# A change to a kernel

A Trainium2 kernel in raw Bass. Each change is traced through the code before it is run; then its result is given, and at the end why.

## The inputs

From the reference program:

~~~python
D_MODEL = 1024
BATCH = 1
SEQ = 512
DEPTH = 1
DEC_BATCH = 8
DEC_SEQ = 1
PAST_LEN = 4096
PAGE_SIZE = 128
N_META = 16
MLA_HEADS = 8
Q_LORA = 384
KV_LORA = 256
NOPE_DIM = 64
ROPE_DIM = 32
V_DIM = 64
ROPE_THETA = 10000.0
Q_BLOCK = 128
RET_HEADS = 4
RET_DK = 128
RET_DV = 128
RET_CHUNK = 128
D_FF = 2816
CONV_W = 3
LN_EPS = 1e-5
RMS_EPS = 1e-6
ALPHA = (2 * DEPTH) ** 0.25
BETA = (8 * DEPTH) ** -0.25
IN_SIZES = (Q_LORA, KV_LORA, ROPE_DIM, RET_HEADS * RET_DK, RET_HEADS * RET_DK, RET_HEADS * RET_DV, RET_HEADS * RET_DV, D_MODEL, D_MODEL)
N_IN = Q_LORA + KV_LORA + ROPE_DIM + 2 * RET_HEADS * RET_DK + 2 * RET_HEADS * RET_DV + 2 * D_MODEL
kernel_name = 'mla_retention_convffn_hybrid_step'
~~~

The reference program's inputs, by name, type and shape:

~~~text
x_prompt: float32 [1, 512, 1024]
x_sample: float32 [8, 1, 1024]
cache_kv_latent: float32 [1, 320, 128, 256]
cache_k_rope: float32 [1, 320, 128, 32]
state_retention: float32 [1, 8, 4, 128, 128]
state_ffn_conv: float32 [1, 8, 2, 2816]
page_table: int32 [8, 32]
meta_tokens: float32 [16, 1024]
ln0_g: float32 [1024]
ln0_b: float32 [1024]
w_in: float32 [1, 1024, 4768]
q_norm_g: float32 [1, 384]
kv_norm_g: float32 [1, 256]
w_uq: float32 [1, 384, 8, 96]
w_uk: float32 [1, 256, 8, 64]
w_uv: float32 [1, 256, 8, 64]
ret_gn_g: float32 [1, 512]
w_attn_out: float32 [1, 512, 1024]
w_ret_out: float32 [1, 512, 1024]
w_o: float32 [1, 1024, 1024]
ln1_g: float32 [1, 1024]
ln1_b: float32 [1, 1024]
w_ffn_in: float32 [1, 1024, 5632]
conv_w: float32 [1, 3, 2816]
conv_b: float32 [1, 2816]
w_ffn_out: float32 [1, 2816, 1024]
ln2_g: float32 [1, 1024]
ln2_b: float32 [1, 1024]
~~~

## The kernel

This version passes the check below. Parts that the changes do not touch are left out, as marked.

~~~python
from contextlib import ExitStack, contextmanager
import numpy as np
import concourse.bass as bass
from concourse import mybir
ALU = mybir.AluOpType
ACT = mybir.ActivationFunctionType
F32 = mybir.dt.float32
F32R = mybir.dt.float32r
I32 = mybir.dt.int32
AX = mybir.AxisListType.X
P = 128
D = 1024
KT = D // P
SEQ, META, DEC = 512, 16, 8
COLS = DEC + META + SEQ
HALF = COLS // 2
T0 = DEC + META
# ... lines 18 to 22 left out
NT = 5
HEADS, NOPE, ROPE, VD = 8, 64, 32, 64
QD_ = NOPE + ROPE
QL, KVL = 384, 256
RH, RD = 4, 128
DFF = 2816
FT = DFF // P
PAGE, NPAGES = 128, 32
PAST = PAGE * NPAGES
NCH = 8
ALPHA = 2.0 ** 0.25
LN_EPS, RMS_EPS = 1e-5, 1e-6
SCALE = float(QD_) ** -0.5
# ... lines 36 to 45 left out
def shape_constants():
# ... lines 47 to 53 left out
    rc, rs = rope_rows(RD // 2)
# ... lines 55 to 94 left out
    def __init__(self, sem, step=1, start=0):
        self.sem, self.step, self.n, self.term, self.inside = sem, step, start, 0, False
# ... lines 97 to 99 left out
    def after(self, k=1):
        self.add(k)
        assert self.n > 0, f"a wait against zero: {self.sem}"
        return self.term + self.n * self.step
# ... lines 104 to 118 left out
def build(nc, ins, outs):
    ctx = ExitStack()
    with ctx:
# ... lines 122 to 139 left out
        AT = fixed("attn_T", [P, 4, COLS])
# ... lines 141 to 146 left out
        SMALL = fixed("small_consts", [P, 82])
        VT = fixed("vectors_T", [P, 9])
        CV = fixed("conv_T", [P, 88])
# ... lines 150 to 160 left out
        IDX = fixed("page_rows", [P, DEC, NCH + 1], I32)
# ... lines 162 to 179 left out
        (RR, HC, RQ, RK, RV, RG, SW, TP, RQD, KDEC, VTOK, KTOK0, VBLK, INT, IN0, RS, ST, OT, OC, OSQ,
         ORS), e1 = plan(
            e0, ("ret_rope", [P, 2, COLS]), ("ret_head", [P, RH, 2 * P + T0 + 8]), ("rq", [P, COLS]),
            ("rk", [P, COLS]), ("rv", [P, COLS]), ("rg", [P, COLS]), ("rot_swap", [P, COLS]),
            ("rot_tmp", [P, COLS]), ("rq_dec", [P, 4, P]), ("k_dec", [P, NT, P]), ("v_tok", [P, NT, P]),
            ("k_tok0", [P, P]), ("v_blocks", [P, DEC, P], F32R), ("inner", [P, 4, P]), ("inner0", [P, T0]),
# ... lines 186 to 189 left out
        (QN, MR, TQ, UQ, UK), e2 = plan(
            0, ("q_lat", [P, 3, COLS]), ("mla_rope", [P, COLS]), ("rope_tmp", [P, 2, COLS]), ("w_uq", [P, 3, 2, P]),
            ("w_uk", [P, 2, P]))
        (KTB, QT, CNT, EX), e3 = plan(e2, ("k_heads", [P, 2, COLS]), ("q_heads", [P, 2, COLS]), ("c_lat", [P, 2, COLS]),
                                      ("probs", [P, 2, 528]))
        assert e2 + 3 * 2 * COLS * 4 <= e0
        (PGA,), e4 = plan(e3, ("pages_c", [P, 6, 4, KVL]))
        (PTS, VB, RTT, CTX, QAB, PB, SSM, OL, SPART, OPART, QBD, QRP, KRT, KRO), e5 = plan(
            e4, ("probs_T", [P, 2, NT, P]), ("v_pair", [P, NT, P]), ("rope_T", [P, 4, NCH, 32]), ("c_tok0", [T0, KVL]),
            ("q_abs", [P, 2, DEC, HEADS]), ("p_sample", [P, 2, 36, HEADS]), ("sm", [P, 2, 48]),
            ("o_lat", [P, 2, HEADS, DEC]), ("score_parts", [P, 2, P]), ("out_parts", [P, KVL]),
            ("q_blocks", [P, 2, 9, 32]), ("q_spread", [P, DEC, 9, HEADS]), ("k_rope_T", [P, COLS]),
            ("k_rope_tok", [P, NT, ROPE]))
        assert e1 <= e5
        (UV, PGR, CTOK), _ = plan(e5, ("w_uv", [P, 2, 512]), ("pages_r", [P, 2, NPAGES, ROPE]), ("c_tok", [P, NT, KVL]))
        late = e5 + 4096
        (QSQ, RIN), _ = plan(late, ("lat_sq", [P, 3, COLS]), ("lat_rms", [P, COLS]))
        UQA = [at("w_uq_all0", e3 - 4224, [P, HEADS, P]), at("w_uq_all1", e4, [P, HEADS, P]),
               at("w_uq_all2", e4 + 5120 + 2560, [P, HEADS, P])]
        UKA = nc.alloc_sbuf_tensor_at("w_uk_all", [P, 2, 512], F32, offset=base + ab_off)
        UKT = nc.alloc_sbuf_tensor_at("w_uk_all_T", [P, 4, 2, P], F32, offset=base + ab_off + 4096)
        CT = nc.alloc_sbuf_tensor_at("pages_T", [P, 4, 8, NCH, 32], F32, offset=base)
        assert NCH * 1024 * 4 <= 2 * KT * COLS * 4
        def in_weights(kind, par, j):
            off = 2 * KT * COLS * 4 + (2 * kind + par) * 8 * SLOT_W * 4 + j * 4 * KVL * 4
            return nc.alloc_sbuf_tensor_at(f"pages_c_w{kind}{par}{j}", [P, 4, KVL], F32, offset=base + off)
# ... lines 216 to 218 left out
        def page(b, c):
            return HOMES[(b * NCH + c) % NH_PG]
# ... lines 221 to 239 left out
        PS = ctx.enter_context(nc.psum_tensor("PS", [P, 8, 512], F32))
        def pair(p, lo=0, hi=P):
            return PS[lo:hi, 2 * p:2 * p + 2, 0:HALF]
        def live_pair(p):
            return PS[:, 2 * p:2 * p + 2, 0:LHALF]
        def two(ap):
            return ap.rearrange("p (a b) -> p a b", a=2)
        def head_space(hh, lo, n, rows=P):
            return PS[0:rows, 4 + 2 * hh:6 + 2 * hh, :].rearrange("p a b -> p (a b)")[:, lo:lo + n]
        def score_width(t):
            return META + P * t if t else META
# ... lines 251 to 258 left out
        names = ("consts_landed consts2_landed vectors_T_ready stats_ready std_ready "
# ... lines 260 to 263 left out
                 "q_full q_taken pair_copied k_full v_full "
                 "tok_full at_full scores_full nmax_ready exp_ready "
# ... lines 266 to 268 left out
                 "o_parts lat_turned s_full s_bank_free mx_ready mx_turned dg_ready "
                 "mx_spread exp_s sum_spread rs_ready pv_chunk pv_full olat_ready "
# ... lines 271 to 278 left out
        S = sems
# ... lines 280 to 295 left out
        N_F2 = N_F1O + 8
        N_F2O = N_F2 + FFN_TILES[1]
# ... lines 298 to 305 stand in the diff
            q = 4 * P * 4
            in_wh = 2 * KT * COLS * 4 + 16384 + 8192 * buf(N_F1 + 1)
# ... lines 308 to 349 left out
        def _(sp):
# ... lines 351 to 364 left out
            sp.dma_start(XK[DEC:T0, 0, :], ins["meta_tokens"]).then_inc(s_x[0], 16)
# ... lines 366 to 374 left out
            sp.dma_start(SMALL[:], consts["small"].ap()).then_inc(c2, 16)
# ... lines 376 to 418 left out
            def head_weights(p):
# ... lines 420 to 425 left out
                sp.dma_start(UK[:], w_uk[:, :, bass.ds(p * P, P)]).then_inc(hw, 16)
# ... lines 427 to 435 left out
            for p in range(1, 4):
                sp.wait_ge(S["v_full"], p)
                head_weights(p)
                if p == 1:
                    sp.wait_ge(S["tok_out_ready"], 2)
                    store(outs[2][0, 0, 0:META, :], CTX[DEC:T0, :])
                    store(outs[2][0, 0, META:, :].rearrange("(t p) c -> p t c", p=P), CTOK[:, 1:NT, :])
                    store(outs[6][0, :, 0, :], CTX[0:DEC, :])
                    store(outs[3][0, 0, 0:META, :], KRO[DEC:T0, 0, :])
# ... lines 445 to 449 left out
            sp.wait_ge(S["q_taken"], 8)
# ... lines 451 to 509 left out
        def _(pool):
            lat_rows = ins["cache_kv_latent"][0].rearrange("n (q r) c -> (n q) (r c)", q=32)
            rope_rows = ins["cache_k_rope"][0].rearrange("n (q r) c -> (n q) (r c)", q=4)
            def chunk(b, c):
# ... lines 514 to 516 left out
                ).then_inc(s_pg[(b * NCH + c) % NH_PG], 16)
# ... lines 518 to 547 left out
        def _(act):
# ... lines 549 to 606 left out
            def swap(scale):
                for lo in (0, 64):
                    ins_ = nc.scalar.activation(two(SW[lo:lo + 64, :]), pair(0, 64 - lo, 128 - lo), ACT.Copy,
                                                scale=scale)
                ins_.then_inc(S["swap_ready"], 1)
            def centred():
                act.wait_ge(fa[2].sem, fa[2].after())
                nc.scalar.activation(two(OC[:]), pair(2), ACT.Copy)
                nc.scalar.activation(two(OSQ[:]), pair(2), ACT.Square).then_inc(S["sq_ready"], 1)
            def deviation():
                act.wait_ge(fa[3].sem, fa[3].after())
                nc.scalar.activation(two(ORS[:]), pair(3), ACT.Sqrt, bias=EPS[:, 0:1]).then_inc(S["sd_ready"], 1)
# ... lines 619 to 622 left out
            def ret_head(prev, n_next):
# ... lines 624 to 632 left out
                nc.scalar.activation(two(RV[:]), pair(1), ACT.Copy).then_inc(s_free[1], 1)
# ... lines 634 to 643 left out
                nc.scalar.activation(two(RG[:]), pair(1), ACT.Silu).then_inc(S["g_ready"], 1)
# ... lines 645 to 652 left out
            nc.scalar.activation(two(QN[:, 0, :]), pair(0), ACT.Copy).then_inc(s_free[0], 1)
            sample_rows_back()
            act.wait_ge(done.sem, done.after())
            nc.scalar.activation(two(QN[:, 1, :]), pair(1), ACT.Copy).then_inc(s_free[1], 1)
# ... lines 657 to 662 left out
            nc.scalar.activation(two(QN[:, 2, :]), pair(0), ACT.Copy).then_inc(s_free[0], 1)
# ... lines 664 to 668 left out
            nc.scalar.activation(two(RIN[:]), pair(2), ACT.Sqrt, bias=EPS[:, 1:2], scale=1.0 / QL
                                 ).then_inc(S["lat_sd"], 1)
            act.wait_ge(fa[0].sem, fa[0].after())
            nc.scalar.activation(two(CNT[:, 0, :]), pair(0), ACT.Copy).then_inc(s_free[0], 1)
            act.wait_ge(done.sem, done.after())
            nc.scalar.activation(two(CNT[:, 1, :]), pair(1), ACT.Copy).then_inc(chain.sem, 1)
            act.wait_ge(s_free[0], 4)
            act.wait_ge(chain.sem, chain.after())
            nc.scalar.activation(QSQ[:, 0:2, :], CNT[:], ACT.Square).then_inc(S["lat_sq"], 1)
# ... lines 678 to 681 left out
            nc.scalar.activation(two(QSQ[:, 2, :]), pair(1), ACT.Sqrt, bias=EPS[:, 1:2], scale=1.0 / KVL
# ... lines 683 to 686 left out
            q_full, k_full, v_full = Count(S["q_full"]), Count(S["k_full"]), Count(S["v_full"])
# ... lines 688 to 695 left out
            def normalise(s):
# ... lines 697 to 700 left out
                nc.scalar.activation(EX[0:r, hh, 0:w], EX[0:r, hh, 0:w], ACT.Copy, scale=SMX[0:r, at_ + 7:at_ + 8]
                                     ).then_inc(S["probs_ready"], 1)
            def probs_back(s):
# ... lines 704 to 709 left out
                nc.scalar.activation(PTS[0:META, hh, 0, 0:r], head_space(hh, 0, r, META), ACT.Copy
# ... lines 711 to 721 left out
            def clear_blocks():
                nc.scalar.activation(QBD[:].rearrange("p a k c -> p (a k c)").rearrange("p (a c) -> p a c", a=9),
                                     IDENT[:, 0:64].unsqueeze(1).to_broadcast([P, 9, 64]), ACT.Copy, scale=0.0
                                     ).then_inc(chain.sem, 1)
            def spread_query():
                act.wait_ge(spread.sem, spread.after())
                for ct in range(2):
                    nc.scalar.activation(QRP[:, :, 4 * ct:4 * ct + 4, :].rearrange("p b g h -> p g b h"),
                                         PS[:, 1, :].rearrange("p (g a b h) -> p g a b h", g=4, a=2, b=DEC)[:, :, ct],
# ... lines 731 to 734 left out
            def stage_query(b):
                for a in range(4):
                    g = slice(32 * a, 32 * a + 32)
                    last = nc.scalar.activation(QBD[g, b % 2, :, HEADS * a:HEADS * (a + 1)], QRP[g, b], ACT.Copy)
                last.then_inc(S["q_staged"], 1)
            def exp_sample(par, part):
                if part == 0:
                    act.wait_ge(mxs.sem, mxs.after())
                    nc.scalar.activation(SSM[:, par, 40:48], PS[:, 1, 392:400], ACT.Copy, scale=-SCALE
                                         ).then_inc(chain.sem, 1)
                    act.wait_ge(chain.sem, chain.after())
                for h in range(4 * part, 4 * part + 4):
                    last = nc.scalar.activation(PB[:, par, 0:33, h],
                                                PS[:, 1, 0:264].rearrange("p (k h) -> p h k", h=HEADS)[:, h],
                                                ACT.Exp, scale=SCALE, bias=SSM[:, par, 40 + h:41 + h],
# ... lines 750 to 754 left out
                nc.scalar.activation(SPART[:].rearrange("p a c -> p (a c)"), PS[:, 0, 0:2 * P], ACT.Copy
                                     ).then_inc(S["parts_back"], 1)
# ... lines 757 to 763 stand in the diff
                nc.scalar.activation(X2H[:, k], XT[:, k], ACT.Copy).then_inc(S["x2_hi"], 1)
# ... lines 765 to 781 stand in the diff
                for hh in range(2):
                    act.wait_ge(q_full.sem, q_full.after())
# ... lines 784 to 794 stand in the diff
                    stage_query(0)
                for j in units(p, 1):
# ... lines 797 to 801 left out
                for j in units(p, 2):
                    sample_act(j)
# ... lines 804 to 809 stand in the diff
                        exps(s + 2)
                    for j in now[1:]:
# ... lines 812 to 819 stand in the diff
                    nc.scalar.activation(CTOK[:, 1:NT, :].rearrange("p (a b) c -> p a (b c)", a=2), PS[:, 4:6, :], ACT.Copy
                                         ).then_inc(S["tok_out_ready"], 1)
# ... lines 822 to 830 left out
            act.wait_ge(S["pv_chunk"], 50)
# ... lines 832 to 837 stand in the diff
            gates, m_added = Count(S["gate_full"]), Count(S["m_added"])
            def gate_back(n, m):
# ... lines 840 to 846 left out
                nc.scalar.activation(two(SG[:, m]), live_pair(GATE_PAIR[m]), ACT.Tanh, scale=0.5).then_inc(S["gate_ready"], 1)
            def merged_hi(jj):
                act.wait_ge(m_added.sem, m_added.after())
                nc.scalar.activation(MH[:, 2 * jj:2 * jj + 2, :], GWA[:], ACT.Copy, scale=0.5).then_inc(S["m_hi"], 1)
            act.wait_ge(S["out_stored"], 16 * 7)
            gate_back(N_MIX, 0)
            outputs_back(DEC - 1)
# ... lines 854 to 856 left out
            for jj in range(4):
# ... lines 858 to 862 left out
                if jj == 0:
                    act.wait_ge(S["rows_set"], 2)
                    for k in (slice(0, 2), slice(2, 4)):
                        nc.scalar.activation(AH[:, k], AT[:, k, DEAD:], ACT.Copy).then_inc(S["ab_hi"], 1)
# ... lines 867 to 903 left out
            def conv_start(m, f):
# ... lines 905 to 916 left out
                nc.scalar.activation(ACC[:, m, DEC:], AB[:, m, 0:LMETA + SEQ], ACT.Identity,
                                     scale=CV[:, bass.ds(f, 1)], bias=CV[:, bass.ds(f + 3 * FT, 1)])
                nc.scalar.activation(ACC[:, m, 0:DEC], PV[:, bass.ds(f, 1), 0:2 * DEC:2].rearrange("p a c -> p (a c)"),
                                     ACT.Identity, scale=CV[:, bass.ds(f, 1)], bias=CV[:, bass.ds(f + 3 * FT, 1)]
# ... lines 921 to 1023 left out
        def _(dve):
# ... lines 1025 to 1105 left out
            def rotate(dst, scale, s_out):
                dve.wait_ge(swap_ready.sem, swap_ready.after())
                V.tensor_tensor(TP[:], SW[:], RR[:, 1, :], ALU.mult)
                V.scalar_tensor_tensor(two(dst), pair(0), scale, two(RR[:, 0, :]), ALU.mult, ALU.mult).then_inc(chain.sem, 1)
# ... lines 1110 to 1114 left out
            def outputs_back(h):
                dve.wait_ge(fd[3].sem, fd[3].after())
                V.tensor_copy(OT[:, DEC:T0], PS[:, 7, DEC:T0])
                V.tensor_copy(OT[:, T0:], PS[:, 6, :])
                dve.wait_ge(fd[2].sem, fd[2].after())
                dve.wait_ge(state_landed.sem, state_landed.after())
                V.scalar_tensor_tensor(ST[:].rearrange("p (a b) v -> p a (b v)", a=2),
                                       ST[:].rearrange("p (a b) v -> p a (b v)", a=2), head_const(h, C_G1, 1),
                                       PS[:, 4:6, :], ALU.mult, ALU.add).then_inc(S["sn_ready"], 1)
# ... lines 1124 to 1138 left out
            def ret_head(h, prev):
# ... lines 1140 to 1153 left out
                V.tensor_scalar(KDEC[0:T0, 0, :], PS[0:T0, 6, 0:P], head_const(h, C_KD0, 1)[0:T0], None, ALU.mult)
# ... lines 1155 to 1161 left out
                V.tensor_tensor(RQD[:], RQ[:, T0:].rearrange("p (t c) -> p t c", t=4),
# ... lines 1163 to 1172 left out
                V.tensor_tensor(VBLK[0:96], VS[0:96, :].bitcast(F32).unsqueeze(1).to_broadcast([96, DEC, P]),
                                SMALL[0:96, 66:74].unsqueeze(2).to_broadcast([96, DEC, P]), ALU.mult)
# ... lines 1175 to 1180 left out
                V.tensor_tensor(IN0[0:T0, :], PS[0:T0, 6, 0:T0], head_const(h, 2 * P, T0)[0:T0], ALU.mult)
# ... lines 1182 to 1196 left out
            outputs_back(RH - 1)
            sample_back()
            V.scalar_tensor_tensor(IDX[:, :, 0:NCH], PTI[:].unsqueeze(2).to_broadcast([P, DEC, NCH]), 32.0,
                                   SMALL[:, 74:82].unsqueeze(1).to_broadcast([P, DEC, NCH]), ALU.mult, ALU.add)
            V.tensor_scalar(IDX[:, :, NCH], PTI[:], 4.0, SMALL[:, 24:25], ALU.mult, ALU.add).then_inc(S["idx_ready"], 1)
# ... lines 1202 to 1211 left out
            def rotated(p, j):
                dve.wait_ge(chain.sem, chain.after(0))
                V.tensor_tensor(two(TQ[R0, 0, :]), pair(p, 96, 128), two(MR[R1, :]), ALU.mult)
                V.tensor_tensor(two(TQ[R0, 1, :]), pair(p, 64, 96), two(MR[R0, :]), ALU.mult).then_inc(chain.sem, 1)
                dve.wait_ge(chain.sem, chain.after())
            rotated(1, 0)
            for j in range(2):
                V.tensor_tensor(KTB[R0, j, :], TQ[R0, 0, :], TQ[R0, 1, :], ALU.add).then_inc(chain.sem, 1)
                chain.add()
            dve.wait_ge(chain.sem, chain.after(0))
            V.tensor_scalar(KTB[R0], KTB[R0], SCALE, None, ALU.mult)
# ... lines 1223 to 1233 left out
            for j in range(2):
                last = V.scalar_tensor_tensor(CNT[:, j, :], CNT[:, j, :], VT[:, 3 + j:4 + j], QSQ[:, 2, :],
# ... lines 1236 to 1240 left out
            def turn_chunk(b, c):
                g = b * NCH + c
                dve.wait_ge(s_pg[g % NH_PG], 16 * (1 + g // NH_PG))
                if b:
                    dve.wait_ge(S["half_scored"], 2 * b - 1 + c // 4)
                V.transpose(CT[:, :, :, c, :].rearrange("p r k i -> p (r k) i"),
                            page(b, c).rearrange("p r (k j) -> p (r k) j", j=32)).then_inc(S["page_turned"], 1)
            scores, q_full = Count(S["scores_full"]), Count(S["q_full"])
            expd = Count(S["exp_ready"])
            def maxima(s):
# ... lines 1251 to 1253 left out
                n = P * (t - 1) + (META if t < NT - 1 else 0)
                if t:
                    V.tensor_tensor(head_space(hh, n, P), head_space(hh, n, P), CAUSAL, ALU.add).then_inc(chain.sem, 1)
                else:
                    V.tensor_tensor(head_space(hh, 0, META, r), head_space(hh, 0, META, r), SMALL[0:r, 0:META], ALU.add
# ... lines 1259 to 1270 left out
            sums = Count(S["sum_spread"])
            lat_turned = Count(S["lat_turned"])
# ... lines 1273 to 1277 left out
            def scores_back(par, b):
                dve.wait_ge(s_full.sem, s_full.after())
                new = PS[0:DEC, 1, 256:264]
                V.tensor_scalar(new, new, SMALL[0:DEC, b + 16:b + 17], None, ALU.add).then_inc(S["s_bank_free"], 1)
                dve.wait_ge(bank_free.sem, bank_free.after())
                V.reduce_max(SSM[:, par, 0:8], PS[:, 1, 0:264].rearrange("p (k h) -> p h k", h=HEADS), AX
# ... lines 1284 to 1290 left out
            def inv_sum(par):
                dve.wait_ge(sums.sem, sums.after())
# ... lines 1293 to 1300 stand in the diff
                dve.wait_ge(S["x2_hi"], q + 1)
                k = slice(2 * q, 2 * q + 2)
                V.tensor_tensor(X2L[:, k], XT[:, k], X2H[:, k].bitcast(F32), ALU.subtract).then_inc(S["x2_split"], 1)
            def sample_dve(j):
# ... lines 1305 to 1325 stand in the diff
                for j in units(p, 0):
                    sample_dve(j)
                for hh in range(2):
                    dve.wait_ge(q_full.sem, q_full.after())
                    if p or hh:
                        dve.wait_ge(S["q_taken"], 2 * p + hh)
                    rotated(2 + hh, hh)
                    V.tensor_tensor(QT[R0, hh, :], TQ[R0, 0, :], TQ[R0, 1, :], ALU.add).then_inc(S["q_taken"], 1)
                if p == 0:
                    dve.wait_ge(S["prep_full"], 3)
                    V.tensor_copy(CTX[:], PS[0:T0, 1, 0:KVL]).then_inc(S["prep_made"], 1)
                    V.tensor_copy(KR8[0:32, :], KRT[0:32, 0:DEC])
                    V.tensor_copy(CN8[:], CNT[:, :, 0:DEC])
                    dve.wait_ge(S["prep_full"], 4)
                    for ct in range(2):
                        for g in range(2):
                            last = V.tensor_copy(QAB[:, ct, :, 4 * g:4 * g + 4].rearrange("p b h -> p h b"),
                                                 PS[:, g, 64 + 32 * ct:96 + 32 * ct].rearrange("p (h b) -> p h b", h=4))
                    last.then_inc(S["prep_made"], 1)
                    for c in range(4):
                        turn_chunk(0, c)
# ... lines 1347 to 1349 left out
                    V.memset(PB[:, :, 33:36, :], 0.0).then_inc(S["rows_set"], 1)
                for j in units(p, 1):
                    sample_dve(j)
# ... lines 1353 to 1359 stand in the diff
                invert_sums(0)
                invert_sums(1)
# ... lines 1362 to 1373 left out
                if p == 0:
                    dve.wait_ge(S["tok_full"], 1)
                    V.tensor_copy(KRO[0:T0, 0, :], PS[0:T0, 7, P:P + ROPE])
# ... lines 1377 to 1380 left out
            heads = OPART[R0, 0:2 * HEADS * DEC].rearrange("p (a h b) -> p a h b", a=2, h=HEADS)
            for j, (rows_, turn_) in enumerate(((slice(96, 128), R1), (R0, R0))):
                V.tensor_tensor(heads[:, j], PS[rows_, 0, 0:HEADS * DEC].rearrange("p (h b) -> p h b", h=HEADS),
                                MR[turn_, 0:DEC].unsqueeze(1).to_broadcast([32, HEADS, DEC]), ALU.mult).then_inc(chain.sem, 1)
# ... lines 1385 to 1391 left out
                sample_dve(j)
            dve.wait_ge(S["pv_chunk"], 52)
# ... lines 1394 to 1401 stand in the diff
            lo(N_MIX + 1, 4)
            latent_out(1, DEC - 1)
            dve.wait_ge(S["s_full"], DEC + 1)
            for hh in range(2):
                last = V.tensor_copy(AT[64 * hh:64 * hh + 64, :, DEAD:DEAD + DEC],
# ... lines 1407 to 1411 left out
            def merge_back(n, m, dst):
# ... lines 1413 to 1418 left out
                V.scalar_tensor_tensor(two(dst[:, m]), two(SG[:, m]), 1.0, live_pair(MERGE_PAIR[m]), ALU.add, ALU.mult
# ... lines 1420 to 1428 left out
            for jj in range(4):
# ... lines 1430 to 1435 left out
                if jj == 0:
                    for j, k in enumerate((slice(0, 2), slice(2, 4))):
                        dve.wait_ge(S["ab_hi"], 2 + j)
                        V.tensor_tensor(AL[:, k], AT[:, k, DEAD:], AH[:, k].bitcast(F32), ALU.subtract
# ... lines 1440 to 1450 left out
            def o_back(j):
                dve.wait_ge(o_full.sem, o_full.after())
                c, n = (LIVE_A, j) if j < 8 else (LIVE_B, O_ORDER_B[j - 8])
                V.scalar_tensor_tensor(TT[:, n, c], XT[:, n, c], ALPHA, PS[:, O_BANK[j % 4], 0:c.stop - c.start],
# ... lines 1455 to 1543 left out
            for part, nf in enumerate(FFN_TILES):
# ... lines 1545 to 1554 left out
                def ffn_in_pair(i, next_a, next_b, between=None):
# ... lines 1556 to 1560 left out
                    for m in range(2):
# ... lines 1562 to 1566 left out
                        V.tensor_tensor(two(GL[:, m]), two(GL[:, m]), live_pair(2 + m), ALU.mult).then_inc(S["h_ready"], 1)
# ... lines 1568 to 1711 left out
        def _(pe):
# ... lines 1713 to 1727 left out
            def small(p, lhs, rhs, done):
                for half in range(2):
                    for i, (a, b) in enumerate(zip(lhs, rhs)):
                        last = T.matmul(PS[:, 2 * p + half, 0:HALF], a, b[:, half * HALF:(half + 1) * HALF],
                                        start=i == 0, stop=i == len(lhs) - 1)
                last.then_inc(done, 1)
# ... lines 1734 to 1787 left out
            def outputs():
# ... lines 1789 to 1793 left out
                T.matmul(PS[:, 7, 0:T0], VTOK[0:T0, 0, :], IN0[0:T0, :], start=True, stop=True).then_inc(s_fd[3], 1)
# ... lines 1795 to 1798 left out
            def sample_out():
                pe.wait_ge(sn.sem, sn.after())
                for b in range(DEC):
                    rows_ = slice(32 * (b % 4), 32 * (b % 4) + 32)
                    last = T.matmul(PS[rows_, 6, 0:P], QBL[:, b, :], ST[:, b, :], start=b < 4, stop=b >= 4,
# ... lines 1804 to 1806 left out
            def sample_sum():
                pe.wait_ge(rows_back.sem, rows_back.after())
                T.matmul(PS[:, 7, 32:32 + DEC], SOUT[:], SMALL[:, 58:58 + DEC], start=True, stop=True).then_inc(s_fd[3], 1)
            def centre():
                pe.wait_ge(ot.sem, ot.after())
                small(2, [CENTRE], [OT], s_fa[2])
            def variance():
                pe.wait_ge(sq.sem, sq.after())
                small(3, [MEAN], [OSQ], s_fa[3])
# ... lines 1816 to 1825 left out
            def ret_head(prev):
# ... lines 1827 to 1874 left out
                T.matmul(PS[0:T0, 6, 0:T0], RK[:, 0:T0], RQ[:, 0:T0], start=True, stop=True)
                T.matmul(PS[:, 6, P:2 * P], KDEC[0:T0, 0, :], VTOK[0:T0, 0, :], start=True, stop=True
# ... lines 1877 to 1904 left out
            small(2, [ONES] * 3, [QSQ[:, j, :] for j in range(3)], s_fa[2])
# ... lines 1906 to 1911 left out
            def scores(s):
# ... lines 1913 to 1915 left out
                if t == NT - 1:
                    T.matmul(head_space(hh, 0, P * t), q, KTB[0:QD_, hh, T0:T0 + P * t], start=True, stop=True)
                    last = T.matmul(head_space(hh, P * t, META), q, KTB[0:QD_, hh, DEC:T0], start=True, stop=True)
                else:
                    last = T.matmul(head_space(hh, 0, score_width(t), r), q, KTB[0:QD_, hh, DEC:T0 + P * t],
                                    start=True, stop=True)
                last.then_inc(S["scores_full"], 1)
            def turn_probs(s):
# ... lines 1924 to 1927 left out
                meta_at, tile_at = (P * t, 0) if t == NT - 1 else (0, META)
                for k in range(t + 1):
                    e0_, w = (meta_at, META) if k == 0 else (tile_at + P * (k - 1), P)
                    last = T.transpose(head_space(hh, k * P, r, w), EX[0:r, hh, e0_:e0_ + w], IDENT[0:r, 0:r])
                last.then_inc(S["probs_turned"], 1)
            def weigh(t):
                r = tile_cols(t)[1]
                for k in range(t + 1):
# ... lines 1936 to 1956 stand in the diff
                pe.wait_ge(S["uk_all_landed"], 16)
                for h in range(HEADS):
# ... lines 1959 to 1965 left out
            def sample_queries():
                for h in range(HEADS):
# ... lines 1968 to 1971 left out
            def turn_sample_tokens():
                for j in range(2):
                    last = T.transpose(PS[0:T0, 1, P * j:P * j + P], CNT[:, j, 0:T0], IDENT)
                last.then_inc(S["prep_full"], 1)
            def absorb_queries():
                pe.wait_ge(S["prep_copied"], 2)
                pe.wait_ge(S["prep_made"], 2)
                for k in range(2):
                    for h in range(HEADS):
                        g, i = divmod(h, 4)
                        rows_, col = slice(64 * g, 64 * g + 64), 64 + (4 * k + i) * DEC
                        last = T.matmul(PS[:, g, col:col + DEC], UKT[rows_, i, k, :], SPART[rows_, 0, DEC * i:DEC * i + DEC],
                                        start=True, stop=True, skip_group_check=True)
                last.then_inc(S["prep_full"], 1)
            def turn_tokens():
                for t in range(1, NT):
                    c, _ = evac_cols(t)
                    for j in range(2):
                        at_ = (t - 1) % 2 * KVL + j * P
                        T.transpose(PS[:, 4 + (t - 1) // 2, at_:at_ + P], CNT[:, j, c], IDENT)
# ... lines 1992 to 1994 left out
                T.transpose(PS[0:T0, 7, P:P + ROPE], KRT[0:ROPE, 0:T0], IDENT[0:ROPE, 0:ROPE]).then_inc(S["tok_full"], 1)
# ... lines 1996 to 2005 left out
            mx, dg, rs = Count(S["mx_ready"]), Count(S["dg_ready"]), Count(S["rs_ready"])
            def score_half(b, a, ks=range(9)):
                par = b % 2
                if 0 in ks:
                    pe.wait_ge(S["page_turned"], b * NCH + 4 * a + 4)
                for k in ks:
                    if k == 8:
                        pe.wait_ge(S["rope_turned"], b + 1)
                    for r in range(4):
                        pages = CT[:, r, k, 4 * a:4 * a + 4, :] if k < 8 else RTT[:, r, 4 * a:4 * a + 4, :]
                        last = T.matmul(PS[32 * r:32 * r + 32, 0, P * a:P * a + P], QBD[:, par, k, :], pages.rearrange("p c i -> p (c i)"),
                                        start=k == 0, stop=k == 8, skip_group_check=True)
                if 8 in ks:
                    last.then_inc(S["half_scored"], 1)
# ... lines 2020 to 2026 left out
            def score_new(b):
                out = PS[0:DEC, 1, 256:264]
                for ct in range(2):
                    T.matmul(out, CN8[:, ct, :], QAB[:, ct, b, :], start=ct == 0, stop=False,
                             skip_group_check=True)
                T.matmul(out, KR8[:], QBD[:, b % 2, 8, 0:HEADS], start=False, stop=True, skip_group_check=True
# ... lines 2033 to 2040 left out
            def sum_spread(par):
                pe.wait_ge(exp_s.sem, exp_s.after())
# ... lines 2043 to 2110 stand in the diff
                if p:
                    for j in units(p, 0):
# ... lines 2113 to 2117 left out
                if p == 0:
                    pe.wait_ge(sd.sem, sd.after())
# ... lines 2120 to 2139 stand in the diff
                    sample_unit(j)
                for s in range(2 * NT):
# ... lines 2142 to 2144 left out
                        sample_unit(j)
                    pe.wait_ge(probs_back.sem, probs_back.after())
# ... lines 2147 to 2153 stand in the diff
                if p == 0:
                    turn_tokens()
            turn_key_weights()
            pe.wait_ge(lat_sq.sem, lat_sq.after())
            small(1, [ONES] * 2, [QSQ[:, j, :] for j in range(2)], s_fa[1])
# ... lines 2159 to 2167 left out
            def gate_tile(n, m, ks=range(8)):
                q, p = (n - N_MIX) // 2, GATE_PAIR[m]
                if 0 in ks:
                    if m == 0:
                        pe.wait_ge(split.sem, split.after())
# ... lines 2173 to 2179 stand in the diff
                ret = q % 2 == 0
                if m == 0:
# ... lines 2182 to 2184 left out
                elif m:
# ... lines 2186 to 2192 left out
                pe.wait_ge(S["x2_split"], q + 1)
                gate_tile(N_MIX, 0, range(2 * q, 2 * q + 2))
# ... lines 2195 to 2214 stand in the diff
                for ct in range(2):
                    last = T.matmul(PS[:, 1, 424 + 16 * p:440 + 16 * p], UV[:, ct, p * P:(p + 1) * P],
                                    OL[:, ct, 2 * p:2 * p + 2, :].rearrange("p h b -> p (h b)"),
                                    start=ct == 0, stop=ct == 1, skip_group_check=True)
# ... lines 2219 to 2225 left out
            def o_tile(n, m, j, ks=range(8)):
# ... lines 2227 to 2232 left out
                for k in ks:
                    for w, xs in ((WH, (MH, ML)), (WL, (MH,))):
                        for i, x in enumerate(xs):
                            last = T.matmul(PS[:, O_BANK[j % 4], 0:c.stop - c.start], w[:, buf(n), k, m * P:(m + 1) * P],
# ... lines 2237 to 2248 left out
            def row_forward(t):
                if t == 1:
                    pe.wait_ge(x_split.sem, x_split.after())
                elif t in (2, 4):
# ... lines 2253 to 2443 left out
~~~

## The check

Each version is built for the chip and then run in the instruction-level simulator with its race detector on. The run must end, and the outputs must be finite and agree with the reference within bounds. A version can fail by a data race, a semaphore race, a deadlock, NaN or inf, wrong values, a read of memory that it has not written, or a refusal by the build. The simulator fills memory that was never written with NaN and refuses most reads of bytes that still belong to an earlier tile.

## Change 1, to the kernel above

~~~diff
--- before.py
+++ after.py
@@ -298,8 +298,8 @@
         N_END = N_F2O + 8
         COL_A, COL_B = slice(0, T0 + 2 * P), slice(T0 + 2 * P, COLS)
         LIVE_A, LIVE_B = slice(0, LT0 + 2 * P), slice(LT0 + 2 * P, LCOLS)
-        GATE_PAIR, MERGE_PAIR = (1, 2), (3, 0)
-        O_BANK = (2, 4, 6, 0)
+        GATE_PAIR, MERGE_PAIR = (2, 3), (1, 0)
+        O_BANK = (4, 6, 2, 0)
         O_ORDER_B = (6, 7, 4, 5, 2, 3, 0, 1)
         Y_SLOTS = tuple((j // 2, j % 2) for j in range(8)) + tuple((2 - j // 2, j % 2) for j in range(6))
         def quarter_homes():
@@ -757,7 +757,7 @@
             pv_full = Count(S["pv_full"])
             def outputs_back(b):
                 act.wait_ge(pv_full.sem, pv_full.after())
-                nc.scalar.activation(OPART[:], PS[:, 0, 256:256 + KVL], ACT.Copy).then_inc(S["o_parts"], 1)
+                nc.scalar.activation(OPART[:], PS[:, 3, 256:256 + KVL], ACT.Copy).then_inc(S["o_parts"], 1)
             def x_again_hi(q):
                 act.wait_ge(S["y_back"], 16)
                 k = slice(2 * q, 2 * q + 2)
@@ -765,17 +765,17 @@
             def sample_act(j):
                 b, u = divmod(j, UNITS)
                 if u == 0 and b:
+                    if b >= 2:
+                        outputs_back(b - 2)
                     exp_sample((b - 1) % 2, 0)
                 if u == 1 and b:
                     exp_sample((b - 1) % 2, 1)
                 if u == 3 and b + 1 < DEC:
                     stage_query(b + 1)
-                if u == 4:
+                if u == 5:
                     parts_back()
                 if b == DEC - 1 and 5 <= u < 9:
                     x_again_hi(u - 5)
-                if u == 9 and b:
-                    outputs_back(b - 1)
             def attn_pair(p):
                 for j in units(p, 0):
                     sample_act(j)
@@ -784,11 +784,11 @@
                     nc.scalar.activation(two(QT[0:64, hh, :]), pair(2 + hh, 0, 64), ACT.Copy).then_inc(S["pair_copied"], 1)
                 act.wait_ge(k_full.sem, k_full.after())
                 for hh in range(2):
-                    last = nc.scalar.activation(two(KTB[0:64, hh, :]), pair(1, 64 * hh, 64 * hh + 64), ACT.Copy, scale=SCALE)
+                    last = nc.scalar.activation(two(KTB[0:64, hh, :]), pair(2, 64 * hh, 64 * hh + 64), ACT.Copy, scale=SCALE)
                 last.then_inc(S["pair_copied"], 1)
                 act.wait_ge(v_full.sem, v_full.after())
-                nc.scalar.activation(VB[0:META, 0, :], PS[0:META, 5, 0:P], ACT.Copy)
-                nc.scalar.activation(VB[:, 1:NT, :], PS[:, 4, :].rearrange("p (t c) -> p t c", t=4), ACT.Copy
+                nc.scalar.activation(VB[0:META, 0, :], PS[0:META, 7, 0:P], ACT.Copy)
+                nc.scalar.activation(VB[:, 1:NT, :], PS[:, 6, :].rearrange("p (t c) -> p t c", t=4), ACT.Copy
                                      ).then_inc(S["pair_copied"], 1)
                 if p == 0:
                     spread_query()
@@ -804,6 +804,10 @@
                 for s in range(2 * NT):
                     now = units(p, 3 + s)
                     probs_back(s)
+                    if s == 2:
+                        act.wait_ge(S["at_full"], 2 * p + 1)
+                        nc.scalar.activation(AT[:, p, DEC:T0], PS[:, 2, 3 * P + DEC:3 * P + T0], ACT.Copy
+                                             ).then_inc(S["pair_copied"], 1)
                     for j in now[:1]:
                         sample_act(j)
                     if s + 2 < 2 * NT:
@@ -812,8 +816,7 @@
                         sample_act(j)
                     if s + 2 < 2 * NT:
                         normalise(s + 2)
-                act.wait_ge(S["at_full"], p + 1)
-                nc.scalar.activation(AT[:, p, DEC:T0], PS[:, 3, DEC:T0], ACT.Copy)
+                act.wait_ge(S["at_full"], 2 * p + 2)
                 nc.scalar.activation(AT[:, p, T0:], PS[:, 2, :], ACT.Copy).then_inc(S["pair_copied"], 1)
                 if p == 0:
                     act.wait_ge(S["tok_full"], 1)
@@ -832,6 +835,7 @@
             hi(N_MIX)
             for j in AFTER_PAIRS[1:]:
                 sample_act(j)
+            outputs_back(DEC - 2)
             exp_sample(1, 0)
             exp_sample(1, 1)
             nc.scalar.activation(BH[:], BT[:, :, DEAD:], ACT.Copy).then_inc(S["ab_hi"], 1)
@@ -1293,8 +1297,9 @@
                 V.reciprocal(SSM[:, par, 32:40], PS[:, 1, 400:408]).then_inc(S["rs_ready"], 1)
             def latent_out(par, b):
                 dve.wait_ge(lat_turned.sem, lat_turned.after())
+                dve.wait_ge(S["rs_ready"], b + 1)
                 V.tensor_tensor(OL[:, :, :, b],
-                                PS[:, 1, 408:424].rearrange("p (a h) -> p a h", a=2),
+                                PS[:, 3, 0:16].rearrange("p (a h) -> p a h", a=2),
                                 SSM[:, par, 32:40].unsqueeze(1).to_broadcast([P, 2, 8]), ALU.mult
                                 ).then_inc(S["olat_ready"], 1)
             def x_again_lo(q):
@@ -1305,21 +1310,23 @@
                 b, u = divmod(j, UNITS)
                 par, more = b % 2, b + 1 < DEC
                 if u == 0:
+                    turn_chunk(b, 6)
+                if u == 1:
+                    if b >= 2:
+                        latent_out(par, b - 2)
                     turn_chunk(b, 7)
-                if u == 6 and b >= 2:
-                    latent_out(par, b - 2)
-                if u == 5 and b:
+                if u == 3 and b:
                     inv_sum(1 - par)
-                if u == 7:
+                if u == 8:
                     scores_back(par, b)
                 if u == 9:
                     max_rows(par)
-                if more and 2 <= u < 6:
-                    turn_chunk(b + 1, u - 2)
-                if more and u == 6:
+                if more and 3 <= u < 7:
+                    turn_chunk(b + 1, u - 3)
+                if more and u == 7:
                     turn_rope(b + 1)
-                if more and u >= 7:
-                    turn_chunk(b + 1, u - 3)
+                if more and u >= 8:
+                    turn_chunk(b + 1, u - 4)
                 if not more and 5 <= u < 9:
                     x_again_lo(u - 5)
             def attn_pair(p):
@@ -1353,7 +1360,7 @@
                 maxima(0)
                 maxima(1)
                 if p == 0:
-                    for c in range(4, 7):
+                    for c in range(4, 6):
                         turn_chunk(0, c)
                 for j in units(p, 2)[:1]:
                     sample_dve(j)
@@ -1394,8 +1401,8 @@
             lo(N_MIX)
             for j in AFTER_PAIRS[3:]:
                 sample_dve(j)
+            latent_out(0, DEC - 2)
             inv_sum(1)
-            latent_out(0, DEC - 2)
             dve.wait_ge(S["ab_hi"], 1)
             V.tensor_tensor(BL[:], BT[:, :, DEAD:], BH[:].bitcast(F32), ALU.subtract).then_inc(S["ab_split"], 1)
             dve.wait_ge(S["pv_chunk"], 64)
@@ -1936,21 +1943,21 @@
                     w = P if k else META
                     for hh in range(2):
                         rows_ = slice(64 * hh, 64 * hh + 64)
-                        out = PS[rows_, 2, P * (t - 1):P * t] if t else PS[rows_, 3, 0:T0]
+                        out = PS[rows_, 2, P * (t - 1):P * t] if t else PS[rows_, 2, 3 * P:3 * P + T0]
                         last = T.matmul(out, VB[0:w, k, rows_], PTS[0:w, hh, k, 0:r], start=k == 0, stop=k == t,
                                         skip_group_check=True)
                 return last
             def project_queries(p, hh):
                 small(2 + hh, [UQ[:, k, hh, :] for k in range(3)], [QN[:, k, :] for k in range(3)], S["q_full"])
             def project_keys():
-                small(1, [UK[:, k, :] for k in range(2)], [CNT[:, k, :] for k in range(2)], S["k_full"])
+                small(2, [UK[:, k, :] for k in range(2)], [CNT[:, k, :] for k in range(2)], S["k_full"])
             def project_values(p):
                 for t in range(NT):
                     c, r = evac_cols(t)
                     if t == 0:
                         c, r = slice(DEC, T0), META
                     for k in range(2):
-                        out = PS[:, 4, P * (t - 1):P * t] if t else PS[0:META, 5, 0:P]
+                        out = PS[:, 6, P * (t - 1):P * t] if t else PS[0:META, 7, 0:P]
                         last = T.matmul(out, CNT[:, k, c], UV[:, k, P * p:P * p + P], start=k == 0, stop=k == 1)
                 last.then_inc(S["v_full"], 1)
             def turn_key_weights():
@@ -2043,68 +2050,66 @@
                 T.matmul(PS[:, 1, 400:408], ONES, SSM[:, par, 24:32], start=True, stop=True,
                          skip_group_check=True).then_inc(S["sum_spread"], 1)
             def latent_turn(b):
-                pe.wait_ge(rs.sem, b + 2)
+                pe.wait_ge(o_parts.sem, o_parts.after())
                 for ct in range(2):
-                    last = T.matmul(PS[:, 1, 408 + 8 * ct:416 + 8 * ct], OPART[:, ct * P:(ct + 1) * P],
+                    last = T.matmul(PS[:, 3, 8 * ct:8 + 8 * ct], OPART[:, ct * P:(ct + 1) * P],
                                     SMALL[:, 58:58 + HEADS], start=True, stop=True)
                 last.then_inc(S["lat_turned"], 1)
             def weigh_chunk(b, c):
                 par = b % 2
                 for r in range(4):
                     k = 4 * c + r
-                    last = T.matmul(PS[32 * r:32 * r + 32, 0, 256:256 + KVL],
+                    last = T.matmul(PS[32 * r:32 * r + 32, 3, 256:256 + KVL],
                                     PB[:, par, k:k + 4, :].rearrange("p k h -> p (k h)"), page(b, c)[:, r, :],
                                     start=c == 0, stop=False, skip_group_check=True)
                 last.then_inc(S["pv_chunk"], 1)
                 if c == NCH - 1:
-                    T.matmul(PS[0:HEADS, 0, 256:256 + KVL], PB[0:DEC, par, 32, :], CTX[0:DEC, :], start=False,
+                    T.matmul(PS[0:HEADS, 3, 256:256 + KVL], PB[0:DEC, par, 32, :], CTX[0:DEC, :], start=False,
                              stop=True, skip_group_check=True).then_inc(S["pv_full"], 1)
             def sample_unit(j):
                 b, u = divmod(j, UNITS)
                 par = b % 2
                 if u == 0:
                     pe.wait_ge(q_staged.sem, q_staged.after())
+                    score_half(b, 0, range(4))
+                if u == 1:
+                    score_half(b, 0, range(4, 9))
                     if b >= 2:
-                        pe.wait_ge(o_parts.sem, o_parts.after())
-                    score_half(b, 0, range(5))
-                if u == 1:
-                    score_half(b, 0, range(5, 9))
-                if u == 2:
-                    score_half(b, 1, range(5))
+                        latent_turn(b - 2)
+                if u == 2 and b:
+                    sum_spread(1 - par)
+                    if b >= 2:
+                        pe.wait_ge(S["olat_ready"], b - 1)
+                    weigh_chunk(b - 1, 0)
+                    weigh_chunk(b - 1, 1)
                 if u == 3:
-                    score_half(b, 1, range(5, 9))
+                    score_half(b, 1, range(4))
                 if u == 4:
-                    if b:
-                        sum_spread(1 - par)
+                    score_half(b, 1, range(4, 9))
+                if u == 5 and b:
+                    weigh_chunk(b - 1, 2)
+                    weigh_chunk(b - 1, 3)
+                if u == 6:
                     pe.wait_ge(parts.sem, parts.after())
                     if b:
-                        weigh_chunk(b - 1, 0)
-                if u == 5:
-                    if b >= 2:
-                        latent_turn(b - 2)
-                    if b:
-                        weigh_chunk(b - 1, 1)
-                        weigh_chunk(b - 1, 2)
-                if u == 6:
-                    if b >= 2:
-                        pe.wait_ge(S["olat_ready"], b - 1)
-                    elif b:
-                        pe.wait_ge(rs.sem, 1)
+                        pe.wait_ge(rs.sem, b)
                     else:
                         pe.wait_ge(S["rows_set"], 1)
                     turn_parts(0)
                     turn_parts(1)
+                if u == 7:
                     score_new(b)
-                if u == 7 and b:
-                    for c in range(3, 6):
-                        weigh_chunk(b - 1, c)
+                    if b:
+                        weigh_chunk(b - 1, 4)
                 if u == 8:
                     max_turn(par)
                     if b:
-                        for c in range(6, NCH):
-                            weigh_chunk(b - 1, c)
+                        weigh_chunk(b - 1, 5)
+                        weigh_chunk(b - 1, 6)
                 if u == 9:
                     max_spread(par)
+                    if b:
+                        weigh_chunk(b - 1, 7)
             q_staged, parts = Count(S["q_staged"]), Count(S["parts_back"])
             o_parts, exp_s = Count(S["o_parts"]), Count(S["exp_s"])
             def attn_pair(p):
@@ -2120,20 +2125,20 @@
                 project_queries(p, 1)
                 if p == 0:
                     pe.wait_ge(normed_l.sem, normed_l.after())
-                else:
-                    pe.wait_ge(S["pair_copied"], 5 * p)
+                pe.wait_ge(S["q_taken"], 2 * p + 1)
+                pe.wait_ge(S["pair_copied"], 6 * p + 1)
                 project_keys()
                 if p == 0:
                     turn_sample_tokens()
                     absorb_queries()
                 pe.wait_ge(S["q_taken"], 2 * p + 2)
-                pe.wait_ge(S["pair_copied"], 5 * p + 2)
+                pe.wait_ge(S["pair_copied"], 6 * p + 2)
                 project_values(p)
                 if p == 0:
                     spread_query()
                 for j in units(p, 1):
                     sample_unit(j)
-                pe.wait_ge(S["pair_copied"], 5 * p + 4)
+                pe.wait_ge(S["pair_copied"], 6 * p + 4)
                 scores(0)
                 scores(1)
                 for j in units(p, 2):
@@ -2147,7 +2152,11 @@
                     if s + 2 < 2 * NT:
                         scores(s + 2)
                     if s % 2:
+                        if s == 3:
+                            pe.wait_ge(S["pair_copied"], 6 * p + 5)
                         last = weigh(s // 2)
+                        if s == 1:
+                            last.then_inc(S["at_full"], 1)
                     for j in now[1:]:
                         sample_unit(j)
                 last.then_inc(S["at_full"], 1)
@@ -2173,7 +2182,7 @@
                     if q:
                         pe.wait_ge(S["gate_ready"], 2 * q + m - 1)
                     else:
-                        pe.wait_ge(S["pair_copied"], 20)
+                        pe.wait_ge(S["pair_copied"], 24)
                 tile(buf(n), m, 8, X2H, X2L, 0, p, None if 7 not in ks else s_done if m else S["gate_full"], ks=ks, n=LHALF)
             def merge_tile(n, m):
                 q, p = (n - N_MIX) // 2, MERGE_PAIR[m]
@@ -2195,20 +2204,13 @@
             for q in range(2, 4):
                 pe.wait_ge(S["x2_split"], q + 1)
                 gate_tile(N_MIX, 0, range(2 * q, 2 * q + 2))
+            latent_turn(DEC - 2)
             sum_spread(1)
-            pe.wait_ge(o_parts.sem, o_parts.after())
-            for c in range(4):
-                weigh_chunk(DEC - 1, c)
-            latent_turn(DEC - 2)
-            for c in range(4, NCH):
+            pe.wait_ge(S["olat_ready"], DEC - 1)
+            for c in range(NCH):
                 weigh_chunk(DEC - 1, c)
             gate_tile(N_MIX, 1, range(4))
-            pe.wait_ge(S["olat_ready"], DEC - 1)
-            pe.wait_ge(o_parts.sem, o_parts.after())
-            for ct in range(2):
-                last = T.matmul(PS[:, 1, 408 + 8 * ct:416 + 8 * ct], OPART[:, ct * P:(ct + 1) * P],
-                                SMALL[:, 58:58 + HEADS], start=True, stop=True)
-            last.then_inc(S["lat_turned"], 1)
+            latent_turn(DEC - 1)
             gate_tile(N_MIX, 1, range(4, 8))
             pe.wait_ge(S["olat_ready"], DEC)
             for p in range(4):
~~~

### Trace

**Step 1. Hunks, in order.**
- `GATE_PAIR` to (2, 3), `MERGE_PAIR` to (1, 0), `O_BANK` to (4, 6, 2, 0).
- ACT `outputs_back` reads bank 3; it moves from u=9 to u=0 of b+2; `parts_back` moves from u=4 to u=5.
- ACT keys are read from pair 2, values from banks 6 and 7.
- ACT copies the t=0 attention output at s=2 from bank 2, 384 up; `pair_copied` becomes 6 per pair, `at_full` 2 per pair.
- ACT tail: `outputs_back(DEC - 2)` before `exp_sample(1, 0)`.
- DVE `latent_out` reads bank 3 cols 0:16 and waits `rs_ready`; the unit schedule shifts; the preload is `range(4, 6)`; the tail order swaps.
- PE: matching banks; sample PV in bank 3 cols 256:512; new unit schedule; new waits; new tail.

**Step 2. Late banks.** Old gate m=0/m=1 and merge m=0 used pairs 1, 2, 3; now 2, 3, 1. Merge m=1 stays on pair 0. `O_BANK` was (2, 4, 6, 0), the first banks of gate0, gate1, merge0, merge1; (4, 6, 2, 0) names the same roles in the same order. The renaming is consistent. The first gate on banks 4-7 waits `pair_copied` 24 = 6*4, after ACT's last probs copies in its FIFO. The first merge on banks 2, 3 comes after `pe.wait_ge(S["olat_ready"], DEC)`. The later waits in merge and o tiles are left out.

**Step 3. `pair_copied`.** Per pair: q0 (+1), q1 (+2), keys (+3), values (+4), AT meta (+5), AT rest (+6). All come from ACT.
- Keys overwrite banks 4, 5, which held q of hh=0. PE waits `q_taken` 2p+1 (DVE's rope half read) and `pair_copied` 6p+1 (ACT's half read). Closed.
- Values overwrite banks 6, 7 after 2p+2 and 6p+2.
- Scores overwrite 4-7 after 6p+4. For p=3: 22. Correct.
- 6p+1 also implies that the previous pair's final AT copy (6p) left bank 2.

Does waiting q_taken earlier deadlock? DVE's first `rotated` needs only `q_full` and earlier units; ACT's QT copies come before its `k_full` wait. No cycle in the printed lines.

**Step 4. Bank 2 meta output.** `weigh(0)` at s=1 writes 384:408, and `weigh(4)` later covers 384:512. PE at s=3 waits 6p+5 before `weigh(1)`. ACT at s=2 waits `at_full` 2p+1, incremented by `weigh(0)`, then copies. Could PE and ACT wait on each other? PE at s=2 needs `probs_back(2)`, which ACT does before the at_full wait; that wait is met at PE s=1. Then ACT reaches 6p+5 without needing PE s=3. No cycle. No other group is open when `weigh(1)` clears bits. Final `at_full` 2p+2 follows `weigh(4)`.

**Step 5. Bank 3 accumulation.** For b=2: PV of sample 0 ran in b=1 at u=2..9 and ended with `pv_full`=1. ACT b=2 u=0 copies bank 3 to OPART. PE u=1 `latent_turn(0)` waits `o_parts` 1, then writes cols 0:16 with start. The PSUM page of the Trainium skill says that start clears the bits of the whole bank on the quadrants written; the sample 0 group has ended and sample 1's first chunk is u=2, so nothing open is cut. DVE u=1 reads cols 0:16 and raises `olat_ready` to 1; PE u=2 waits b-1 = 1 before `weigh_chunk(1, 0)`. That closes both the collision and the clearing. Middle b=5: `olat_ready` 4, `o_parts` 4, consistent. The first PV, b=1, finds pair 1's readers of the preparation long ordered before.

`c == 0` starts four groups on different quadrants; the final matmul adds onto quadrant 0. Unchanged apart from the bank.

**Step 6. Tail.** ACT after the units: `outputs_back(6)`, `exp_sample(1, 0/1)`. PE: `latent_turn(6)` (o_parts 7), `sum_spread(1)`, `olat_ready` 7, eight chunks, gate part, `latent_turn(7)` (o_parts 8). DVE: `latent_out(0, 6)` needs rs_ready 7, given by b=1..7's `inv_sum`; then `inv_sum(1)` makes 8; later `latent_out(1, 7)` needs 8. ACT's `outputs_back(7)` follows `gate_back(N_MIX, 0)`, whose gate tile PE finished before `latent_turn(6)`. Nothing circles.

**Step 7. Bank 1.** `sum_spread` at u=2 waits `exp_s`, after ACT's exps read 0:264. DVE `inv_sum` at u=3 reads 400:408; PE's next bank 1 write is at u=6 after `rs.sem` >= b. At b=1 that is 1, given by DVE u=3 of b=1; at b=7, 7. The old olat wait there is no longer needed because the latent columns left bank 1. `score_new` at u=7, `scores_back` at DVE u=8, `max_turn` at PE u=8 after `mx_ready`.

**Step 8. Bank 0.** The `o_parts` wait at u=0 went; does anything guard `score_half(b, 0)`? ACT's `parts_back` of b-1 is awaited by PE at u=6 of b-1. Closed. `parts_back` at ACT u=5 follows PE's u=4 end of half 1. SPART is rewritten only after ACT's u=0 `mxs` wait, later than the previous `turn_parts`.

**Step 9. QBD, PB, OPART reuse.** `stage_query(b+1)` at u=3 overwrites what `score_new(b-1)` read at u=7 of b-1; ACT's `mxs` wait at u=0 of b follows it. PB parity for b-1 was last read by `weigh_chunk(b-3)`; ACT's `outputs_back(b-2)` waits a later `pv_full` first. OPART's previous reader `latent_turn(b-3)` precedes that same pv_full on PE.

**Step 10. Page order.** Chunks of b+1: u=3..6 give 0-3, u=7 the rope, u=8, 9 give 4, 5; next u=0 gives 6, u=1 gives 7. For b=0 the preload is 0-3, then 4, 5, then 6, 7. All eight, once. PE u=0 needs 8b+4, u=1 the rope, u=3 needs 8b+8, given at DVE u=1. There DVE first waits `lat_turned`, which PE u=1 gives without chunk 7. CT overwrites: chunk 4 of b+1 waits half_scored 2b+2, from PE u=4. Fine.

Page homes: could slower weighing starve the ring? At DVE u=1 of b+1, chunk 7 is g=8b+15 with 8b weighed, a need of 16 homes; the old u=0 needed the same 16, and its chunk 3 needed 17. The new order does not ask for more. `NH_PG` and Pool's waits are left out.

**Step 11. pv_chunk constants.** ACT waits 50: now reached at b=7 u=2 (48+2). DVE waits 52: reached at u=5, before PE u=6 needs `parts_back`. With `AFTER_PAIRS` starting at u=4 or u=5, neither blocks. Its definition is left out. 64 still closes on the tail's eight chunks. The values still name the same finished chunks.

**Step 12. Same-unit dependence.** PE u=8 now waits on DVE u=8, which waits on PE u=7; the u=9 pair already has this shape. Interleaving with the main loop rests partly on unseen lines, but the printed ones show no reversal.

**Step 13. Forecast.** No fault found. The riskiest access is `weigh_chunk(b - 1, 0)` restarting bank 3 beside DVE's read of cols 0:16; `pe.wait_ge(S["olat_ready"], b - 1)` closes it. The remaining risk is a deadlock or bank race through omitted waits. The version is expected to pass.

Verdict before the run: it passes the check (chance of passing: 83 in 100).

### Result

The version passed the check. It also gave the right result on a Trainium2 chip.

## Why change 1 passed

A near version failed with a data race:

~~~text
RaceCondition: Single-core race (core 0)
READ(sm_122) without proper synchronization with prior op WRITE(sm_122) which is DVE instruction #490, but this READ is only synchronized with DVE instructions through #489.
Prior Instruction I-3423 : DVE Reciprocal wait:S[sum_spread]>=8 out=[dt.float32@sm_122_set+80:[[96, 128], [1, 8]]] in=[dt.float32@PS_set+912:[[4096, 128], [1, 8]]]  update:S[rs_ready]++1
Current Instruction I-3430 : DVE TensorTensor wait:S[lat_turned]>=8 out=[dt.float32@o_lat_123_set+7:[[128, 128], [8, 16]]] in=[dt.float32@PS_set+1536:[[4096, 128], [1, 16]], dt.float32@sm_122_set+80:[[96, 128], [0, 2], [1, 8]]] op=AluOpType.mult  update:S[olat_ready]++1
~~~

From that version to this one:

~~~diff
--- before.py
+++ after.py
@@ -1298,4 +1298,5 @@
             def latent_out(par, b):
                 dve.wait_ge(lat_turned.sem, lat_turned.after())
+                dve.wait_ge(S["rs_ready"], b + 1)
                 V.tensor_tensor(OL[:, :, :, b],
                                 PS[:, 3, 0:16].rearrange("p (a h) -> p a h", a=2),
~~~

The tightest place is the tail on DVE. `inv_sum(1)` writes `SSM[:, 1, 32:40]`, and `latent_out(1, DEC - 1)` reads it. The VectorE page states that program order and the DRAIN do not make a same-engine read-after-write safe, though one DVE instruction in between removed the stale read it measured. The check's race detector asks for a wait that covers the write.

Before the change, `inv_sum(1)` preceded `latent_out(0, DEC - 2)`, and PE waited `olat_ready` 7 before raising the last `lat_turned`. That count covered the reciprocal. `latent_turn` also waited `rs.sem` at `b + 2`.

The change swaps the two DVE calls and makes `latent_turn` wait `o_parts`. `olat_ready` 7 then precedes `inv_sum(1)`, and no printed PE wait asks for `rs_ready` 8. Earlier samples stay covered by PE's `pe.wait_ge(rs.sem, b)` at u=6, up to 7 for sample 6.

`dve.wait_ge(S["rs_ready"], b + 1)` supplies the missing 8. The near version differs only by this line. Its message names that pair: Reciprocal I-3423, waiting `sum_spread>=8`, and TensorTensor I-3430, waiting `lat_turned>=8`, synchronized only through DVE #489 while the write is #490. What the near version does on a chip is not run.

The trace in hindsight. The forecast was right. Step 6 decided it: it counted `rs_ready` 8 for `latent_out(1, 7)`, but did not say that the last `lat_turned` no longer covers the reciprocal. Step 13 instead ranked the bank 3 restart as riskiest; that access is closed by the quoted wait.

Step 10 is false in "with 8b weighed, a need of 16 homes": PE's u=2 may weigh two more chunks first, since `latent_out` precedes chunk 7 on DVE, so chunk 7 needs 14. The most in the new order is 15, for chunk 6 at u=0 with 8b weighed and for chunk 3 at u=6. The conclusion there, no greater need, stands.

Steps 2, 10, 11 and 12 rested partly on left-out lines: later merge waits, `NH_PG`, `AFTER_PAIRS` and the interleaving. The pass settles those doubts for the simulator, and the chip gave the right result.

To carry over. When a change reorders two DVE calls or drops a cross-engine wait, recheck each DVE read of a value DVE itself wrote: a wait or an explicit drain must cover that write, on the last trip too.
